# Waits on the stores of the gated half-products before the merge of a branch's blocks into the running sum

A Trainium2 kernel in raw Bass, reviewed for correctness before it was run.

## The reference

~~~python
import math
import jax, jax.numpy as jnp
from jax import lax
import numpy as np
D_MODEL = 1024
BATCH = 1
SEQ = 512
DEPTH = 2
DEC_BATCH = 1
DEC_SEQ = 256
PAST_LEN = 128
GRID_W = 64
N_BRANCH = 3
BRANCH_WIDTH = D_MODEL // 2
ROPE_THETA = 10000.0
EPS = 1e-6
NEG = -1e30
A_QK_DIM = 64
A_V_DIM = 2 * A_QK_DIM
A_HEADS = BRANCH_WIDTH // A_V_DIM
A_QK_WIDTH = 2 * A_HEADS * A_QK_DIM
Q_BLOCK = 128
B_HEAD_DIM = 64
B_HEADS = BRANCH_WIDTH // B_HEAD_DIM
NA_KH = 8
NA_KW = 16
C_GROUPS = ((128, 1), (512, 4), (2048, 16))
C_HEAD_DIM = 128
C_HEADS_PER_GROUP = BRANCH_WIDTH // C_HEAD_DIM
C_HEADS = len(C_GROUPS) * C_HEADS_PER_GROUP
C_QKV_WIDTH = C_HEADS * C_HEAD_DIM
C_QBLOCK = 64
COL_A_Q = 0
COL_A_K = COL_A_Q + A_QK_WIDTH
COL_A_V = COL_A_K + A_QK_WIDTH
COL_B_Q = COL_A_V + BRANCH_WIDTH
COL_B_K = COL_B_Q + BRANCH_WIDTH
COL_B_V = COL_B_K + BRANCH_WIDTH
COL_C_Q = COL_B_V + BRANCH_WIDTH
COL_C_K = COL_C_Q + C_QKV_WIDTH
COL_C_V = COL_C_K + C_QKV_WIDTH
COL_Z = COL_C_V + C_QKV_WIDTH
COL_G = COL_Z + N_BRANCH * BRANCH_WIDTH
IN_WIDTH = COL_G + N_BRANCH * D_MODEL
kernel_name = 'hybrid_gated_encoder'
def rms_norm(x, g):
    xf = x.astype(jnp.float32)
    y = xf * lax.rsqrt(jnp.mean(xf * xf, axis=-1, keepdims=True) + EPS) * g.astype(jnp.float32)
    return y.astype(x.dtype)
def rope_tables(S, d):
    inv = ROPE_THETA ** (-jnp.arange(0, d, 2, dtype=jnp.float32) / d)
    ang = jnp.arange(S, dtype=jnp.float32)[:, None] * inv[None, :]
    return jnp.cos(ang), jnp.sin(ang)
def apply_rope(x, cos, sin):
    half = x.shape[-1] // 2
    xf = x.astype(jnp.float32)
    x1, x2 = xf[..., :half], xf[..., half:]
    return jnp.concatenate([x1 * cos - x2 * sin, x2 * cos + x1 * sin], axis=-1).astype(x.dtype)
def split_heads(t, n, d):
    B, S, _ = t.shape
    return t.reshape(B, S, n, d).transpose(0, 2, 1, 3)
def merge_heads(t):
    B, H, S, d = t.shape
    return t.transpose(0, 2, 1, 3).reshape(B, S, H * d)
def diff_attention(q, k, v, lam):
    B, H, _, S, dq = q.shape
    nblk = S // Q_BLOCK
    scale = dq ** -0.5
    q_blocks = q.reshape(B, H, 2, nblk, Q_BLOCK, dq).transpose(3, 0, 1, 2, 4, 5)
    def block(qb):
        s = jnp.einsum('bhmqd,bhmkd->bhmqk', qb, k).astype(jnp.float32) * scale
        p = jax.nn.softmax(s, axis=-1)
        w = p[:, :, 0] - lam * p[:, :, 1]
        return jnp.einsum('bhqk,bhkd->bhqd', w.astype(v.dtype), v)
    o = lax.map(block, q_blocks)
    return o.transpose(1, 2, 0, 3, 4).reshape(B, H, S, v.shape[-1])
def neighborhood_attention(q, k, v, rpb):
    B, H, S, d = q.shape
    rows = S // GRID_W
    kh = min(NA_KH, rows)
    scale = d ** -0.5
    q = q.reshape(B, H, rows, GRID_W, d)
    k = k.reshape(B, H, rows, GRID_W, d)
    v = v.reshape(B, H, rows, GRID_W, d)
    qc = jnp.arange(GRID_W)
    kc = jnp.arange(GRID_W)
    cs = jnp.clip(qc - NA_KW // 2, 0, GRID_W - NA_KW)
    col_ok = (kc[None, :] >= cs[:, None]) & (kc[None, :] < cs[:, None] + NA_KW)
    col_off = jnp.clip(kc[None, :] - qc[:, None], -(NA_KW - 1), NA_KW - 1) + NA_KW - 1
    rpb_cols = rpb.astype(jnp.float32)[:, :, col_off]
    def row(r):
        rs = jnp.clip(r - kh // 2, 0, rows - kh)
        qr = lax.dynamic_index_in_dim(q, r, axis=2, keepdims=False)
        kr = lax.dynamic_slice_in_dim(k, rs, kh, axis=2)
        vr = lax.dynamic_slice_in_dim(v, rs, kh, axis=2)
        row_off = rs + jnp.arange(kh) - r + NA_KH - 1
        bias = rpb_cols[:, row_off].transpose(0, 2, 1, 3)
        s = jnp.einsum('bhqd,bhrkd->bhqrk', qr, kr).astype(jnp.float32) * scale + bias[None]
        s = jnp.where(col_ok[:, None, :], s, NEG)
        p = jax.nn.softmax(s, axis=(-2, -1))
        return jnp.einsum('bhqrk,bhrkd->bhqd', p.astype(v.dtype), vr)
    o = lax.map(row, jnp.arange(rows))
    return o.transpose(1, 2, 0, 3, 4).reshape(B, H, S, d)
def dilated_group(q, k, v, window, dil):
    B, H, S, d = q.shape
    L = S // dil
    hw = window // (2 * dil)
    scale = d ** -0.5
    def sub(t):
        return t.reshape(B, H, L, dil, d).transpose(0, 1, 3, 2, 4)
    qs, ks, vs = sub(q), sub(k), sub(v)
    nb = -(-L // C_QBLOCK)
    Lp = nb * C_QBLOCK
    span = C_QBLOCK + 2 * hw
    qs = jnp.pad(qs, ((0, 0), (0, 0), (0, 0), (0, Lp - L), (0, 0)))
    kv_pad = ((0, 0), (0, 0), (0, 0), (hw, Lp - L + hw), (0, 0))
    ks = jnp.pad(ks, kv_pad)
    vs = jnp.pad(vs, kv_pad)
    qi = jnp.arange(C_QBLOCK)
    kj = jnp.arange(span)
    band = jnp.abs(kj[None, :] - hw - qi[:, None]) <= hw
    def blk(b):
        start = b * C_QBLOCK
        q_b = lax.dynamic_slice_in_dim(qs, start, C_QBLOCK, axis=3)
        k_b = lax.dynamic_slice_in_dim(ks, start, span, axis=3)
        v_b = lax.dynamic_slice_in_dim(vs, start, span, axis=3)
        key_idx = start + kj - hw
        ok = band & ((key_idx >= 0) & (key_idx < L))[None, :]
        s = jnp.einsum('bhrqd,bhrkd->bhrqk', q_b, k_b).astype(jnp.float32) * scale
        s = jnp.where(ok, s, NEG)
        m = jnp.max(s, axis=-1, keepdims=True)
        e = jnp.exp(s - m)
        den = jnp.sum(e, axis=-1, keepdims=True)
        o = jnp.einsum('bhrqk,bhrkd->bhrqd', (e / den).astype(v_b.dtype), v_b)
        return o, (m + jnp.log(den))[..., 0]
    o, lse = lax.map(blk, jnp.arange(nb))
    o = o.transpose(1, 2, 3, 0, 4, 5).reshape(B, H, dil, Lp, d)[:, :, :, :L]
    lse = lse.transpose(1, 2, 3, 0, 4).reshape(B, H, dil, Lp)[:, :, :, :L]
    o = o.transpose(0, 1, 3, 2, 4).reshape(B, H, S, d)
    lse = lse.transpose(0, 1, 3, 2).reshape(B, H, S)
    return o, lse
def dilated_mixture(q, k, v):
    outs, lses = [], []
    for g, (window, dil) in enumerate(C_GROUPS):
        sl = slice(g * C_HEADS_PER_GROUP, (g + 1) * C_HEADS_PER_GROUP)
        o, lse = dilated_group(q[:, sl], k[:, sl], v[:, sl], window, dil)
        outs.append(o)
        lses.append(lse)
    alpha = jax.nn.softmax(jnp.stack(lses, axis=0), axis=0)
    y = jnp.einsum('gbhs,gbhsd->bhsd', alpha, jnp.stack(outs, axis=0).astype(jnp.float32))
    return y.astype(q.dtype)
def encoder_layer(x, c, layer_idx, cos_a, sin_a, cos_c, sin_c, ln_g, w_ada, b_ada, w_in,
                  qn_a, kn_a, lam_q1, lam_k1, lam_q2, lam_k2, subln_a, qn_b, kn_b, rpb_b,
                  qn_c, kn_c, w_br, w_out):
    B, S, _ = x.shape
    mod = jax.nn.silu(c) @ w_ada + b_ada
    shift, scale, gate = jnp.split(mod, 3, axis=-1)
    h = rms_norm(x, ln_g) * (1.0 + scale[:, None, :]) + shift[:, None, :]
    def cols(lo, width):
        return h @ w_in[:, lo:lo + width]
    qa = cols(COL_A_Q, A_QK_WIDTH).reshape(B, S, A_HEADS, 2, A_QK_DIM).transpose(0, 2, 3, 1, 4)
    ka = cols(COL_A_K, A_QK_WIDTH).reshape(B, S, A_HEADS, 2, A_QK_DIM).transpose(0, 2, 3, 1, 4)
    va = split_heads(cols(COL_A_V, BRANCH_WIDTH), A_HEADS, A_V_DIM)
    qa = apply_rope(rms_norm(qa, qn_a), cos_a, sin_a)
    ka = apply_rope(rms_norm(ka, kn_a), cos_a, sin_a)
    lam_init = 0.8 - 0.6 * math.exp(-0.3 * layer_idx)
    f32 = jnp.float32
    lam = (jnp.exp(jnp.sum(lam_q1.astype(f32) * lam_k1.astype(f32)))
           - jnp.exp(jnp.sum(lam_q2.astype(f32) * lam_k2.astype(f32))) + lam_init)
    ya = diff_attention(qa, ka, va, lam)
    ya = merge_heads(rms_norm(ya, subln_a) * (1.0 - lam_init))
    qb = rms_norm(split_heads(cols(COL_B_Q, BRANCH_WIDTH), B_HEADS, B_HEAD_DIM), qn_b)
    kb = rms_norm(split_heads(cols(COL_B_K, BRANCH_WIDTH), B_HEADS, B_HEAD_DIM), kn_b)
    vb = split_heads(cols(COL_B_V, BRANCH_WIDTH), B_HEADS, B_HEAD_DIM)
    yb = merge_heads(neighborhood_attention(qb, kb, vb, rpb_b))
    qc = apply_rope(rms_norm(split_heads(cols(COL_C_Q, C_QKV_WIDTH), C_HEADS, C_HEAD_DIM), qn_c), cos_c, sin_c)
    kc = apply_rope(rms_norm(split_heads(cols(COL_C_K, C_QKV_WIDTH), C_HEADS, C_HEAD_DIM), kn_c), cos_c, sin_c)
    vc = split_heads(cols(COL_C_V, C_QKV_WIDTH), C_HEADS, C_HEAD_DIM)
    yc = merge_heads(dilated_mixture(qc, kc, vc))
    merged = None
    for i, y_i in enumerate((ya, yb, yc)):
        z = cols(COL_Z + i * BRANCH_WIDTH, BRANCH_WIDTH)
        g = cols(COL_G + i * D_MODEL, D_MODEL)
        u = jax.nn.sigmoid(g) * ((y_i * jax.nn.silu(z)) @ w_br[i])
        merged = u if merged is None else merged + u
    out = merged @ w_out
    return x + gate[:, None, :] * out
def setup_inputs(seed: int = 0) -> dict:
    key = jax.random.key(seed)
    ks = jax.random.split(key, 22)
    f32 = jnp.float32
    def nrm(k, shape, s):
        return jax.random.normal(k, shape, f32) * s
    def gain(k, shape):
        return 1.0 + 0.02 * jax.random.normal(k, shape, f32)
    return {
        'x_prompt': nrm(ks[0], (BATCH, SEQ, D_MODEL), 1.0),
        'x_sample': nrm(ks[1], (DEC_BATCH, DEC_SEQ, D_MODEL), 1.0),
        'c_prompt': nrm(ks[2], (BATCH, D_MODEL), 1.0),
        'c_sample': nrm(ks[3], (DEC_BATCH, D_MODEL), 1.0),
        'ln_g': gain(ks[4], (DEPTH, D_MODEL)),
        'w_ada': nrm(ks[5], (DEPTH, D_MODEL, 3 * D_MODEL), D_MODEL ** -0.5),
        'b_ada': nrm(ks[6], (DEPTH, 3 * D_MODEL), 0.02),
        'w_in': nrm(ks[7], (DEPTH, D_MODEL, IN_WIDTH), D_MODEL ** -0.5),
        'qn_a': gain(ks[8], (DEPTH, A_QK_DIM)),
        'kn_a': gain(ks[9], (DEPTH, A_QK_DIM)),
        'lam_q1': nrm(ks[10], (DEPTH, A_QK_DIM), 0.1),
        'lam_k1': nrm(ks[11], (DEPTH, A_QK_DIM), 0.1),
        'lam_q2': nrm(ks[12], (DEPTH, A_QK_DIM), 0.1),
        'lam_k2': nrm(ks[13], (DEPTH, A_QK_DIM), 0.1),
        'subln_a': gain(ks[14], (DEPTH, A_V_DIM)),
        'qn_b': gain(ks[15], (DEPTH, B_HEAD_DIM)),
        'kn_b': gain(ks[16], (DEPTH, B_HEAD_DIM)),
        'rpb_b': nrm(ks[17], (DEPTH, B_HEADS, 2 * NA_KH - 1, 2 * NA_KW - 1), 0.1),
        'qn_c': gain(ks[18], (DEPTH, C_HEAD_DIM)),
        'kn_c': gain(ks[19], (DEPTH, C_HEAD_DIM)),
        'w_br': nrm(ks[20], (DEPTH, N_BRANCH, BRANCH_WIDTH, D_MODEL), BRANCH_WIDTH ** -0.5),
        'w_out': nrm(ks[21], (DEPTH, D_MODEL, D_MODEL), D_MODEL ** -0.5),
    }
def reference(x_prompt, x_sample, c_prompt, c_sample, ln_g, w_ada, b_ada, w_in, qn_a, kn_a,
              lam_q1, lam_k1, lam_q2, lam_k2, subln_a, qn_b, kn_b, rpb_b, qn_c, kn_c, w_br, w_out):
    def run(x, c):
        S = x.shape[1]
        cos_a, sin_a = rope_tables(S, A_QK_DIM)
        cos_c, sin_c = rope_tables(S, C_HEAD_DIM)
        for l in range(DEPTH):
            x = encoder_layer(x, c, l, cos_a, sin_a, cos_c, sin_c, ln_g[l], w_ada[l], b_ada[l], w_in[l],
                              qn_a[l], kn_a[l], lam_q1[l], lam_k1[l], lam_q2[l], lam_k2[l], subln_a[l],
                              qn_b[l], kn_b[l], rpb_b[l], qn_c[l], kn_c[l], w_br[l], w_out[l])
        return x
    y_prompt = run(x_prompt, c_prompt)
    y_sample = run(x_sample, c_sample)
    return (y_prompt, y_sample)
_drawn_inputs = setup_inputs
def setup_inputs(seed=0):
    import zlib
    import numpy as np
    out = dict(_drawn_inputs(seed))
    spreads = {}
    factors = {'ln_g': 6.128,
     'qn_a': 8.0,
     'kn_a': 8.0,
     'lam_q1': 8.0,
     'lam_k1': 8.0,
     'lam_q2': 16.746,
     'lam_k2': 4.44,
     'subln_a': 8.0,
     'qn_b': 8.0,
     'kn_b': 8.0,
     'rpb_b': 8.0,
     'qn_c': 8.0,
     'kn_c': 8.0}
    for name, (base, spread) in spreads.items():
        noise = np.random.default_rng([zlib.crc32(name.encode()), seed]).standard_normal(out[name].shape)
        drawn = base * np.exp(spread * noise) if base else spread * noise
        out[name] = __import__('jax').numpy.asarray(drawn.astype(out[name].dtype))
    for name, factor in factors.items():
        out[name] = (out[name] * factor).astype(out[name].dtype)
    return out
~~~

## The kernel before

This version passed the check below.

Parts that the change does not touch are left out, as marked.

~~~python
from contextlib import ExitStack
import math
import numpy as np
import concourse.bass as bass
from concourse import mybir
F32 = mybir.dt.float32
F32R = mybir.dt.float32r
BF16 = mybir.dt.bfloat16
U16 = mybir.dt.uint16
ALU = mybir.AluOpType
ACT = mybir.ActivationFunctionType
AX = mybir.AxisListType
P = 128
D = 1024
DEPTH = 2
SEQ, DEC = 512, 256
TOK = SEQ + DEC
KC = D // P
BW = D // 2
HK = BW // P
TILES = TOK // P
GRID_W = 64
NA_KH, NA_KW = 8, 16
EPS = 1e-6
NEG = -1e30
LOWEST = -3.0e38
GROUPS = ((0, SEQ // P, SEQ), (SEQ // P, DEC // P, DEC))
COLS = ((0, SEQ), (SEQ, DEC))
HEADS = 4
NG = dict(A=1, B=1, C=3)
SEGS = dict(A=4, B=4, C=2)
PIECE = 1536
RING = 4
ADA = 3 * P
ADA_GROUPS = (8, 3)
ROW_GAIN = dict(A=0, B=256, C=512)
ROW_LAM = 768
COL_LN, COL_ADA, COL_SUB, NCOLS = 0, 8, 56, 57
FIRST = 16
JOINT, APART = SEQ // P, (1, 2)
RPB_PAD = 64
RPB_HEAD = (2 * NA_KH - 1) * (2 * NA_KW - 1)
RPB_ALL = RPB_HEAD + 2 * RPB_PAD
RP = 7 * 31 + 32
RS = 3 * 31 + 64 + 2
OUTPUTS = ([(f, half) for f in range(4) for half in range(2)] + [(f, 0) for f in range(4, KC)]
           + [(f, 1) for f in range(4, KC)])
PROMPT_OUT = OUTPUTS.index((KC - 1, 0))
AHEAD = 2
HALF = TOK // 2
SUPER = 4
MERGE_ORDER = ("C", "A", "B")
PARKED = ("A", "B")
GROUP_ORDER = (("C", 0), ("zA", 0), ("C", 1), ("zA", 1), ("C", 2), ("zB", 0), ("C", 3),
               ("A", 0), ("A", 1), ("zB", 1), ("A", 2), ("A", 3),
               ("B", 0), ("B", 1), ("B", 2), ("B", 3))
PRODUCTS = (("R", "T1", "S1"), ("P", "W11", "X11"), ("Q", "T2", "S2"), ("R", "W22", "S4"), ("Q", "T3", "S3"),
            ("P", "W21", "X12"), ("Q", "T4", "X22"))
PLACE = {w: i for i, (_, w, _) in enumerate(PRODUCTS)}
QUARTERS = ("W12", "W11", "W22", "W21")
COMBOS = ("T1", "T2", "T3", "T4")
HI_ORDER = ("W11", "T1", "W22", "T2", "T3", "W21", "T4")
LO_ORDER = ("W11", "T1", "W22", "T3", "T2", "W21", "T4")
HI_AT = {5: ("W11",), 6: ("T1",), 7: ("W22", "T2"), 8: ("T3",), 9: ("W21",), 10: ("T4",)}
LO_AT = {6: ("W11",), 7: ("T1",), 8: ("W22",), 9: ("T3",), 10: ("T2",)}
LATE_LO = {0: ("W21",), 1: ("T4",)}
FIRST_HI_AT = {3: ("W11", "T1"), 4: ("W22", "T2"), 5: ("T3",), 6: ("W21",)}
FIRST_LO_AT = {4: ("W11", "T1"), 5: ("W22",), 6: ("T3",), 7: ("T2",)}
COMBO_AT = {5: ("T1",), 6: ("T2", "T3"), 8: ("T4",)}
FIRST_LATE_LO = {2: ("W21",), 3: ("T4",)}
SHORT_COMBO_AT, SHORT_HI_AT, SHORT_LO_AT = {4: ("T1",), 6: ("T2",)}, {4: ("W11",), 5: ("T1",), 6: ("W22",)}, {6: ("T1", "W11")}
OWN_COMBO_AT = {0: ("T3",), 2: ("T4",)}
OWN_HI_AT = {0: ("T2",), 1: ("T3", "W21"), 3: ("T4",)}
OWN_LO_AT = {0: ("T2",), 1: ("W22",), 2: ("T3",), 4: ("W21",), 5: ("T4",)}
OWN_PART_AT = 1
SHORT_LO_ORDER = ("T1", "W11", "T2", "W22", "T3", "W21", "T4")
MIXES = ("S1", "S2", "S3", "S4")
MIX_PIECES = [(n, k) for n in range(10) for k in range(HK)]
MIX_HI_AT = {4: "S1", 5: "S2", 6: "S3"}
MIX_LO_AT = {5: "S1", 6: "S2"}
MIX_LO_ORDER = ("S1", "S2", "S4", "S3")
BLOCKS = ((0, 1), (1, 1), (0, 0), (1, 0))
BLOCK_AT = {3 + n: block_ for n, block_ in enumerate(BLOCKS)}
SWISH_Y_AT, KEEP_AT = (5, 7, 9, 12), (6, 8, 10, 13)
OUT_EARLY = 4
OUT_HI_AT = {("s", 1): (0,), ("s", 2): (1,), ("s", 3): (2,), ("s", 4): (3,), ("b", 1): (4,), ("b", 2): (5,),
             ("b", 3): (7,)}
OUT_LO_AT = {("s", 2): (0,), ("s", 3): (1,), ("s", 4): (2,), ("s", 5): (3,), ("b", 2): (4,), ("b", 3): (5,)}
OUT_ORDER = (0, 1, 2, 3, 4, 5, 7, 6)
def layer_units(l):
# ... lines 91 to 107 left out
    for kind, j in GROUP_ORDER:
        out.extend(("s", l, kind, j, i) for i in range(len(PRODUCTS)))
        if kind in MERGE_ORDER:
            out.extend(("b", l, kind, j, m) for m in range(len(BLOCKS)))
    out.extend(("o", l, 2 * f + half) for f, half in OUTPUTS)
    return out
LAYER_UNITS = [layer_units(l) for l in range(DEPTH)]
UNITS = [u for units in LAYER_UNITS for u in units]
AT = {u: n for n, u in enumerate(UNITS)}
# ... lines 117 to 126 left out
ALL_GROUPS = [g for l in range(DEPTH) for g in groups_of(l)]
GATES = [g for g in ALL_GROUPS if g[1] in MERGE_ORDER]
SWISHED = [g for g in ALL_GROUPS if g[1] not in MERGE_ORDER]
# ... lines 130 to 134 left out
def after_swish(g):
    return group_before(g) in SWISHED
def group_before(g):
    n = groups_of(g[0]).index(g)
    return groups_of(g[0])[n - 1] if n else None
# ... lines 140 to 150 left out
MOVES = {("B", 3, 0, 4): range(0, 4), ("B", 3, 0, 5): range(4, 7), ("C", 0, 0, 0): range(7, KC + 1)}
# ... lines 152 to 171 left out
OPENED = [opened(u) for u in UNITS]
ATT = [a for a in OPENED if a is not None]
AT_TILE = {a: n for n, a in enumerate(OPENED)}
ATT_AT = {a: n for n, a in enumerate(ATT)}
# ... lines 176 to 201 left out
SCORED, CROSSED, VALUED, TOPPED, COPIED, TAKEN = steps()
PARK_IN = {(l, "A"): AT_TILE[l, "A", HEADS - 1, TILES - 1] + 3 for l in range(DEPTH)}
PARK_IN.update({a[:2]: n for n, taken in TAKEN.items() for a in taken if a[1:] == ("B", HEADS - 1, TILES - 1)})
SWISHED_IN, KEPT_IN = ({AT[("s", *g, 0)] + d: [(g, m)] for g in SWISHED for d, m in zip(at, BLOCKS)}
# ... lines 206 to 214 left out
TURNED = turned_events()
TURNED_BEFORE = {e: next((b for b in reversed(TURNED[:n]) if b[0] == e[0]), None)
# ... lines 217 to 225 left out
FIRST_USE, LAST_USE = {}, {}
# ... lines 227 to 230 left out
PIECES = list(FIRST_USE)
SLOT_OF, BEFORE_IN_SLOT = {}, {}
_held = [None] * RING
BEFORE_GROUPS = {}
# ... lines 235 to 247 left out
WIDTH = dict(q=PIECE, z=D, o=D, a=2 * PIECE)
STORED = {p: n for n, p in enumerate(p for p in PIECES if p[0] != "a")}
FIRST_PIECES = [[p for p in PIECES if p[:3] == ("q", l, "A") and p[3] < 2] for l in range(DEPTH)]
BY_NORM = [p for pieces in FIRST_PIECES for p in pieces]
# ... lines 252 to 265 left out
SPLIT_IN = split_slots()
LOW_IN = {n + (3 if p[0] == "o" and p[2] in (1, 2) else 1): p for n, p in SPLIT_IN.items()}
assert len(LOW_IN) == len(SPLIT_IN)
SPLIT_ORDER = [p for n in range(len(UNITS)) for p in
# ... lines 270 to 283 left out
def build(nc, x_in, c_in, w, w_gate, w_branch, w_mod, w_first, rows, cols, ada_first, rpb, ident_in, sum_in, rope_a, rope_c, mask_c, mask_s, mask_b, lam_c, y):
    ctx = ExitStack()
    with ctx:
# ... lines 287 to 372 left out
        yz_kept = nc.dram_tensor("yz_kept", (DEPTH * len(PARKED), P, HK, TOK), F32, kind="Internal").ap()
        parked = nc.dram_tensor("parked", (DEPTH * len(PARKED), P, HK, TOK), F32, kind="Internal").ap()
# ... lines 375 to 411 left out
        def pt(name, banks):
            return ctx.enter_context(nc.psum_tensor(name, [P, banks * 512], F32))
# ... lines 414 to 418 left out
        def sem(name):
            return ctx.enter_context(nc.semaphore(name))
# ... lines 421 to 528 left out
        gated = tally("gated", [(g, m) for g in ALL_GROUPS for m in BLOCKS])
        swished = tally("swished", [(g, m) for g in SWISHED for m in BLOCKS])
        y_part_in = tally("y_part_in", [(g, m) for g in SWISHED for m in BLOCKS], unit=16)
        yz_part = tally("yz_part", [(g, m) for g in SWISHED for m in BLOCKS])
        yz_kept_out = {m: tally(f"yz_kept_out{n}", SWISHED, unit=16) for n, m in enumerate(BLOCKS)}
        mix_step = tally("mix_step", [(l, *p) for l in layers for p in MIX_PIECES])
        mix_hi_ready = tally("mix_hi_ready", [(l, m) for l in layers for m in MIXES])
# ... lines 536 to 572 left out
        ROPE = dict(A=(cos_a, 32), C=(cos_c, 64))
# ... lines 574 to 630 left out
        def _(sp):
# ... lines 632 to 665 left out
            def load_quarters(g):
                before = group_before(g)
                second_before = group_before(before) if before else None
                n = ALL_GROUPS.index(g)
                for q in QUARTERS:
                    if before in SWISHED and q == "W21":
                        load_part(before, 1)
                    if second_before in SWISHED and q in ("W11", "W22"):
                        load_part(second_before, 2 if q == "W11" else 3)
                    if q == "W12":
# ... lines 676 to 696 left out
            def load_part(g, n):
                if n == 0:
                    sp.wait_ge(*park_done.at((g[0], g[1][1])))
                    if SWISHED.index(g):
                        sp.wait_ge(*yz_part.at((SWISHED[SWISHED.index(g) - 1], BLOCKS[-1])))
                    sp.wait_ge(*pv_ready.at((g[0], "C", HEADS - 1, TILES - 1)))
                else:
                    sp.wait_ge(*yz_part.at((g, BLOCKS[n - 1])))
                sp.dma_start(y_part[:], kept_block(parked, g, BLOCKS[n])).then_inc(*y_part_in.inc((g, BLOCKS[n])))
            def load_back(l, kind):
                sp.wait_ge(*proj_ready.at(("b", l, MERGE_ORDER[MERGE_ORDER.index(kind) - 1], SUPER - 1, 3)))
                for j in range(2):
                    for m in BLOCKS:
# ... lines 710 to 713 left out
            def load_groups(l):
                for g in groups_of(l):
                    if group_before(g):
                        load_quarters(g)
                    else:
                        load_branch(g)
                    if g in SWISHED:
                        load_part(g, 0)
                    if g in GATES and gate_after(g):
# ... lines 723 to 802 left out
        def _(pe):
# ... lines 804 to 820 left out
            def multiply(u):
                g, i = group_unit(u), u[4]
                bank, w_, x = PRODUCTS[i]
                before = group_before(g)
                if before:
                    if i == 0:
                        pe.wait_ge(*summed.at((before, "C12")))
                    if i == 1 and before in SWISHED:
                        pe.wait_ge(*swished.at((before, (0, 0))))
                    elif i == 1:
# ... lines 831 to 1122 left out
        def _(act):
# ... lines 1124 to 1362 left out
            def keep(u):
                g, name = group_unit(u), "M5" if u[4] == 0 else "M1"
                before = group_before(g)
                act.wait_ge(*proj_ready.at(u))
                if before and name == "M5":
                    act.wait_ge(*summed.at((before, "C22")))
                if before in SWISHED and name == "M1":
                    act.wait_ge(*swished.at((before, (1, 0))))
                elif before and name == "M1":
# ... lines 1372 to 1374 left out
            def sigmoid(u):
                g = group_unit(u)
                before = group_before(g)
                block_ = BLOCK_AT[u[4]]
                buf = (z_sig if g in SWISHED else sig_of)[block_]
                if g in SWISHED and block_ == (0, 1):
                    act.wait_ge(*part_ready.at(("b", *before, 2)))
                if g in SWISHED and block_ == (1, 1):
                    act.wait_ge(*part_ready.at(("b", *before, 3)))
                if g in SWISHED and block_ in ((0, 1), (1, 1)) and SWISHED.index(g):
                    last = SWISHED[SWISHED.index(g) - 1]
                    act.wait_ge(*yz_kept_out[(1, 0) if block_ == (0, 1) else block_].at(last))
                if g in SWISHED and block_ == (1, 0):
                    act.wait_ge(*yz_kept_out[0, 1].at(g))
                if block_ == (0, 0):
                    act.wait_ge(*proj_ready.at(u))
                    if before in SWISHED:
                        act.wait_ge(*yz_kept_out[0, 0].at(before))
                    elif before:
# ... lines 1394 to 1404 left out
            def s_high(g, c):
                i = PLACE[c]
                act.wait_ge(*(combo_ready.at((g, c)) if c in COMBOS else quarter_in[c].at(g)))
                if c == "T4" and group_before(g) is None:
                    act.wait_ge(*proj_ready.at(("z", g[0], "C", 7)))
                act.activation(s_hi[i][:], s_raw[i][:], ACT.Copy).then_inc(*s_hi_ready.inc((g, c)))
# ... lines 1411 to 1452 left out
            for n, u in enumerate(UNITS):
# ... lines 1454 to 1498 left out
                if u[0] in "sb":
                    g, at = group_unit(u), u[4] + (0 if u[0] == "s" else len(PRODUCTS))
                    if group_before(g) is None:
                        if at == 0:
                            mix_high(l, "S4")
# ... lines 1504 to 1510 left out
                    if after_swish(g):
                        for c in OWN_HI_AT.get(at, ()):
                            s_high(g, c)
                    if g in GATES and gate_after(g) and at == (2 if group_before(g) else 5):
                        branch_high(gate_after(g))
                    if not last_group(g):
                        for c in (SHORT_HI_AT if g in SWISHED else HI_AT).get(at, ()):
                            s_high(group_after(g), c)
                    else:
# ... lines 1520 to 1541 left out
        def _(dve):
# ... lines 1543 to 1717 left out
                src = turned if kind in ROPE else gained
                r = bass.AP(y3.tensor, y3.offset, [y3.ap[0], [1, segs], [0, d]])
                if u != items[0]:
                    dve.wait_ge(*turned_t.at(("t", items[items.index(u) - 1])))
                if kind in ROPE:
                    dve.wait_ge(*rope_done.at(u))
                dve.wait_ge(*newton_step.at((u, 2)))
                dve.tensor_tensor(qk[:].rearrange("p (s d) -> p s d", s=segs),
                                  src[:].rearrange("p (s d) -> p s d", s=segs), r, ALU.mult
                                  ).then_inc(*qk_ready.inc(u))
            def tops(a):
                l, kind, h, t = a
                n = ATT_AT[a]
                grp = group_of(t)
                keys = keys_of(kind, t)
                tp = top[:, n % 4, :]
                pr = probs[n % 2]
                before = UNITS[AT_TILE[a] - 1]
                if before[0] == "z":
                    dve.wait_ge(*yz_ready.at(before))
                dve.wait_ge(*score_ready.at(mate(a)))
                if paired(a) and ATT_AT[a]:
                    dve.wait_ge(*pt_ready.at(ATT[ATT_AT[a] - 2]))
                if kind == "A":
                    dve.tensor_reduce(tp, ps_score[:].rearrange("p (m k) -> p m k", m=2)[:, :, 0:keys], AX.X,
                                      ALU.max).then_inc(*top_ready.inc(a))
                elif kind == "B":
                    dve.wait_ge(*bias_ready.at((l, h, bias_part(t))))
                    settle()
                    for m in range(2):
                        s = slice(512 * m, 512 * m + keys)
                        c0 = score_at(a, m)
                        op = dve.tensor_tensor_reduce(pr[:, s], ps_score[:, c0:c0 + keys], bias[bias_part(t)][:, m, :], 1.0, LOWEST,
                                                      ALU.add, ALU.max, tp[:, m:m + 1])
                        if m == 0:
                            continue
                        op.then_inc(*masked.inc(a))
                    dve.wait_ge(*masked.at(a))
                else:
                    table, w0 = (mc, t * 256) if grp == 0 else (ms, (1 - (t - 4)) * P)
                    mine = (8 if grp == 0 else 3) * P
                    settle()
                    dve.tensor_tensor_reduce(pr[:, 0:keys], ps_score[:, 0:keys], table[:, w0:w0 + keys], 1.0, LOWEST,
                                             ALU.add, ALU.max, tp[:, 0:1]).then_inc(*masked.inc(a))
                    dve.wait_ge(*masked.at(a))
                    settle()
                    dve.tensor_tensor_reduce(pr[:, keys:keys + 256], ps_score[:, keys:keys + 256],
                                             table[:, mine:mine + 256], 1.0, tp[:, 0:1], ALU.add, ALU.max,
                                             tp[:, 1:2]).then_inc(*top_ready.inc(a))
                if kind != "B":
                    dve.wait_ge(*top_ready.at(a))
                src = tp[:, 1:2] if kind == "C" else tp
                dst = ntop[:, n % 4, 0:1] if kind == "C" else ntop[:, n % 4, :]
                dve.tensor_scalar(dst, src, -1.0, None, ALU.mult).then_inc(*ntop_ready.inc(a))
            def divisors(a):
                l, kind, h, t = a
                i = ATT_AT[a]
                keys = keys_of(kind, t)
                n = 1 if kind == "C" else 2
                dve.wait_ge(*exp_ready.at(a))
                dve.reciprocal(rden[:, i % 4, 0:n], den[:, i % 4, 0:n]).then_inc(*rden_ready.inc(a))
                dve.wait_ge(*rden_ready.at(a))
                if narrow(a):
                    return
                if kind != "A":
                    for m in range(n):
                        part = probs[i % 2][:, 512 * m:512 * m + keys] if kind == "B" else probs[i % 2][:, 0:keys + 256]
                        op = dve.tensor_scalar(part, part, rden[:, i % 4, m:m + 1], None, ALU.mult)
                    op.then_inc(*weight_ready.inc(a))
                else:
                    dve.scalar_tensor_tensor(out=mix[:, i % 4, :], in0=rden[:, i % 4, 1:2], scalar=lam[:, 3:4],
                                             in1=den[:, i % 4, 0:1], op0=ALU.mult, op1=ALU.mult
                                             ).then_inc(*mix_ready.inc(a))
                    dve.wait_ge(*mix_ready.at(a))
                    pr = probs[i % 2]
                    dve.scalar_tensor_tensor(out=pr[:, 0:keys], in0=pr[:, 512:512 + keys],
                                             scalar=mix[:, i % 4, 0:1], in1=pr[:, 0:keys], op0=ALU.mult,
                                             op1=ALU.add).then_inc(*weight_ready.inc(a))
            def scale_y(a):
                n = ATT_AT[a]
                rows_before = [b for b in ATT[:n] if by_rows(b)]
                if rows_before:
                    dve.wait_ge(*turned_t.at(("y", rows_before[-1])))
                if narrow(a):
                    dve.wait_ge(*pv_ready.at(a))
                    dve.wait_ge(*rden_ready.at(a))
                    dve.tensor_scalar(y_tok[:], ps_pv[:, 0:P], rden[:, n % 4, 0:1], None, ALU.mult
                                      ).then_inc(*y_ready.inc(a))
                    return
                dve.wait_ge(*y_rstd.at(a))
                dve.tensor_scalar(y_tok[:], ps_pv[:, 0:P], rden[:, n % 4, 0:1], y_ss[:, 2:3],
                                  ALU.mult, ALU.mult).then_inc(*y_ready.inc(a))
            def modulate(u):
                _, l, e = u
                s0 = 3 * e if l == 0 else FIRST + 3 * e
                n = 2 * min(3, 24 - s0)
                dve.wait_ge(*turned_out.at(("t", u)))
                dve.tensor_tensor(mod[:].rearrange("p f g -> p (f g)")[:, 2 * s0:2 * s0 + n], mod_new[:, e % 2, 0:n],
                                  col[:, COL_ADA + 2 * s0:COL_ADA + 2 * s0 + n], ALU.add).then_inc(*mod_summed.inc(u))
            def gate(u):
                i = u[3]
                bank = bank_of(u)
                c0, m = COLS[i % 2]
                dve.wait_ge(*act_read.at(u))
                if i >= 2:
                    dve.wait_ge(*(yz_lo_ready if u[2] == "C" else yz_ready).at((*u[:3], i - 2)))
                dve.tensor_tensor(prod[:, i % 2, 0:m], ps_proj[:, bank:bank + m], sig[:, i % 2, 0:m], ALU.mult
                                  ).then_inc(*dve_read.inc(u))
                last = (u[1], u[2], i // 2, 3 if i % 2 == 0 else 5)
                if by_rows(last):
                    dve.wait_ge(*turned_out.at(("y", last)))
                else:
                    dve.wait_ge(*y_out.at(last))
                dve.wait_ge(*dve_read.at(u))
                new, old = prod[:, i % 2, 0:m], y_t[:, i // 2, c0:c0 + m]
                out = new if u[2] == "C" else old
                if u[2] == "A" and i % 2 == 0:
                    new = new.rearrange("p (x r k) -> p r k x", r=4, k=8)
                    out = old = old.rearrange("p (r k x) -> p r k x", r=4, k=8)
                dve.tensor_tensor(out, new, old, ALU.mult).then_inc(*yz_ready.inc(u))
            def gated_low(u):
                i = u[3]
                c0, m = COLS[i % 2]
                dve.wait_ge(*yz_hi_ready.at(u))
                dve.tensor_tensor(yz_lo[:, i // 2, c0:c0 + m], prod[:, i % 2, 0:m],
                                  yz_hi[:, i // 2, c0:c0 + m].bitcast(F32), ALU.subtract).then_inc(*yz_lo_ready.inc(u))
            def move_low(l, n):
                dve.wait_ge(*proj_ready.at(("q", l, "B", 3, 0, 3)))
                if n > 0:
                    dve.wait_ge(*lo_moved.at((l, n - 1)))
                dst, src = move_views(act_lo, yz_hi[:, 1, 0:SEQ], n)
                dve.tensor_copy(dst, src).then_inc(*lo_moved.inc((l, n)))
            def merge(u):
                l, kind, j = g = group_unit(u)
                th, ch = BLOCKS[u[4]]
                bank = bank_of(u)
                out = merged[:, 2 * j + ch, th * HALF:(th + 1) * HALF]
                new = part[u[4] % 2][:]
                dve.wait_ge(*gated.at((g, BLOCKS[u[4]])))
                dve.wait_ge(*proj_ready.at(u))
                if group_before(g) in SWISHED and u[4] < 2:
                    dve.wait_ge(*yz_kept_out[(1, 0) if u[4] == 0 else (1, 1)].at(group_before(g)))
                if kind == MERGE_ORDER[0]:
                    if u[3:] == (0, 0):
                        dve.wait_ge(*mix_lo_ready.at((l, MIX_LO_ORDER[-1])))
                    dve.tensor_tensor(out, ps_proj[:, bank:bank + HALF], sig_of[BLOCKS[u[4]]][:], ALU.mult
                                      ).then_inc(*dve_read.inc(u))
                    dve.sem_inc(*part_ready.inc(u))
                    return
                dve.tensor_tensor(new, ps_proj[:, bank:bank + HALF], sig_of[BLOCKS[u[4]]][:], ALU.mult
                                  ).then_inc(*dve_read.inc(u))
                dve.wait_ge(*dve_read.at(u))
                dve.tensor_tensor(out, out, new, ALU.add).then_inc(*part_ready.inc(u))
            def add_up(u):
                g = group_unit(u)
                before = group_before(g)
                if u[4] == PLACE["T2"]:
                    dve.wait_ge(*proj_ready.at(u))
                    dve.wait_ge(*kept_ready.at((g, "M1")))
                    if before in SWISHED:
                        dve.wait_ge(*swished.at((before, (0, 1))))
                    elif before:
                        dve.wait_ge(*dve_read.at(("b", *before, 0)))
                    dve.tensor_tensor(sum2[:], sum_bank(u), kept1[:], ALU.add).then_inc(*summed.inc((g, "U2")))
                if u[4] == PLACE["W22"]:
                    dve.wait_ge(*proj_ready.at(u))
                    dve.wait_ge(*summed.at((g, "U2")))
                    dve.tensor_tensor(sum2[:], sum_bank(u), sum2[:], ALU.add).then_inc(*summed.inc((g, "C12")))
                if u[4] == PLACE["T3"]:
                    dve.wait_ge(*proj_ready.at(u))
                    if before in SWISHED:
                        dve.wait_ge(*swished.at((before, (1, 1))))
                    elif before:
                        dve.wait_ge(*dve_read.at(("b", *before, 1)))
                    dve.tensor_tensor(sum3[:], sum_bank(u), kept1[:], ALU.add).then_inc(*summed.inc((g, "U3")))
                    dve.wait_ge(*summed.at((g, "U3")))
                    dve.wait_ge(*kept_ready.at((g, "M5")))
                    dve.tensor_tensor(sum3[:], sum3[:], kept5[:], ALU.add).then_inc(*summed.inc((g, "C22")))
                if u[4] == PLACE["T4"]:
                    dve.wait_ge(*proj_ready.at(u))
                    dve.tensor_tensor(kept1[:], sum_bank(u), kept1[:], ALU.add).then_inc(*summed.inc((g, "C21")))
            def swish(u):
                g, block_ = group_unit(u), BLOCK_AT[u[4]]
                dve.wait_ge(*gated.at((g, block_)))
                value = ps_score[:, 0:HALF] if block_ == (0, 0) else sig_of[block_][:]
                dve.tensor_tensor(z_sig[block_][:], value, z_sig[block_][:], ALU.mult).then_inc(*swished.inc((g, block_)))
            def swish_y(g, block_):
                dve.wait_ge(*y_part_in.at((g, block_)))
                dve.wait_ge(*swished.at((g, block_)))
                dve.tensor_tensor(z_sig[block_][:], z_sig[block_][:], y_part[:], ALU.mult).then_inc(*yz_part.inc((g, block_)))
            def combine_part(g):
                dve.wait_ge(*proj_ready.at(product(group_before(g), "T4")))
                dve.wait_ge(*quarter_in["W21"].at(g))
                dve.wait_ge(*s_hi_ready.at((g, "T2")))
                dve.tensor_tensor(s_raw[PLACE["T4"]][:], s_raw[PLACE["W21"]][:], s_hi[PLACE["T2"]][:].bitcast(F32),
                                  ALU.subtract).then_inc(*combo_part.inc(g))
            def combine(g, c):
                before = group_before(g)
                if before:
                    dve.wait_ge(*proj_ready.at(product(before, c)))
                elif PLACE[c] < 6:
                    dve.wait_ge(*proj_ready.at(UNITS[LAST_USE[BEFORE_GROUPS[g[0]][PLACE[c] // 3]]]))
                if c == "T1":
                    dve.wait_ge(*quarter_in["W12"].at(g))
                    dve.wait_ge(*quarter_in["W11"].at(g))
                    first, second_ = w12, s_raw[PLACE["W11"]]
                if c == "T2":
                    dve.wait_ge(*quarter_in["W22"].at(g))
                    dve.wait_ge(*combo_ready.at((g, "T1")))
                    first, second_ = s_raw[PLACE["W22"]], s_raw[PLACE["T1"]]
                if c == "T3":
                    first, second_ = s_raw[PLACE["W22"]], w12
                if c == "T4" and after_swish(g):
                    dve.wait_ge(*combo_part.at(g))
                    dve.wait_ge(*s_lo_ready.at((g, "T2")))
                    first, second_ = s_raw[PLACE["T4"]], s_lo[PLACE["T2"]][:].bitcast(F32)
                elif c == "T4":
                    dve.wait_ge(*quarter_in["W21"].at(g))
                    dve.wait_ge(*combo_ready.at((g, "T2")))
                    first, second_ = s_raw[PLACE["W21"]], s_raw[PLACE["T2"]]
                dve.tensor_tensor(s_raw[PLACE[c]][:], first[:], second_[:], ALU.subtract
                                  ).then_inc(*combo_ready.inc((g, c)))
            def s_low(g, c):
                i = PLACE[c]
                dve.wait_ge(*s_hi_ready.at((g, c)))
                taken = {"W11": "T1", "T1": "T2", "W22": "T3", "T2": "T4", "W21": "T4"}.get(c)
                if taken and not (c == "T2" and after_swish(g)):
                    dve.wait_ge(*combo_ready.at((g, taken)))
                dve.tensor_tensor(s_lo[i][:], s_raw[i][:], s_hi[i][:].bitcast(F32), ALU.subtract
                                  ).then_inc(*s_lo_ready.inc((g, c)))
            def branch_low(g):
                b = parity(g)
                dve.wait_ge(*wb_hi_ready.at(g))
                dve.tensor_tensor(wb_lo[b][:], wb_raw[b][:], wb_hi[b][:].bitcast(F32), ALU.subtract
                                  ).then_inc(*wb_lo_ready.inc(g))
            def mix_piece(l, n, k):
                hi = {x: quadrant(act_hi, x).bitcast(F32)[:, k, :] for x in ("11", "12", "21", "22")}
                lo = {x: quadrant(act_lo, x).bitcast(F32)[:, k, :] for x in ("11", "12", "21", "22")}
                s1, s2, s3, s4 = (mix_raw[:, i, k, :] for i in range(4))
                out, a, b, op = ((s1, hi["21"], hi["22"], ALU.add), (s2, lo["21"], lo["22"], ALU.add), (s1, s1, s2, ALU.add),
                                 (s3, hi["11"], hi["21"], ALU.subtract), (s4, lo["11"], lo["21"], ALU.subtract),
                                 (s3, s3, s4, ALU.add), (s2, s1, hi["11"], ALU.subtract), (s2, s2, lo["11"], ALU.subtract),
                                 (s4, hi["12"], s2, ALU.subtract), (s4, s4, lo["12"], ALU.add))[n]
                if n > 0:
                    dve.wait_ge(*mix_step.at((l, n - 1, k)))
                elif k == 0:
                    dve.wait_ge(*hi_moved.at((l, KC)))
                    dve.wait_ge(*lo_moved.at((l, KC)))
                    if l > 0:
                        for p in range(2 * KC - 3, 2 * KC):
                            dve.wait_ge(*y_kept[p % 3].at((l - 1, p)))
                dve.tensor_tensor(out, a, b, op).then_inc(*mix_step.inc((l, n, k)))
            def mix_low(l, m):
                dve.wait_ge(*mix_hi_ready.at((l, m)))
                dve.tensor_tensor(mixed(m, 1), mix_raw[:, MIXES.index(m)], mixed(m, 0).bitcast(F32), ALU.subtract
                                  ).then_inc(*mix_lo_ready.inc((l, m)))
            def back_low_part(l, kind, k):
                dve.wait_ge(*back_hi.at((l, kind, k)))
                dve.tensor_tensor(yz_lo[:, k, :], y_t[:, k, :], yz_hi[:, k, :].bitcast(F32), ALU.subtract
                                  ).then_inc(*back_lo.inc((l, kind, k)))
            def out_low(l, k):
                dve.wait_ge(*out_hi_ready.at((l, k)))
                for (dst, src), (hi, _) in zip(out_views(k, out_part(k, 1)), out_views(k, out_part(k, 0))):
                    op = dve.tensor_tensor(dst, src, hi.bitcast(F32), ALU.subtract)
                op.then_inc(*out_lo_ready.inc((l, k)))
            def begin_output(l):
                for k in OUT_ORDER[-2:]:
                    out_low(l, k)
                dve.wait_ge(*out_lo_ready.at((l, OUT_ORDER[-1])))
                if l + 1 < DEPTH:
                    prepare(l + 1)
                    scale_gain(l + 1)
            added = [2] * DEPTH
            def finish_squares(l):
                while added[l] < len(OUTPUTS):
                    add_squares(l + 1, added[l])
                    added[l] += 1
            def finish_output(u):
                l, p = u[1], output_place(u)
                f, half = OUTPUTS[p]
                bank = bank_of(u)
# ... lines 1999 to 2024 left out
            for n, u in enumerate(UNITS):
# ... lines 2026 to 2049 left out
                if u1 is not None and u1[0] == "s":
                    add_up(u1)
                swishes = u2 is not None and u2[0] == "s" and group_unit(u2) in SWISHED and u2[4] > 2
                if swishes and u2[4] != 4:
                    swish(u2)
                if u1 is not None and u1[0] == "b":
                    merge(u1)
                if u[0] in "sb":
                    g, at = group_unit(u), u[4] + (0 if u[0] == "s" else len(PRODUCTS))
                    if after_swish(g):
                        if at == OWN_PART_AT:
                            combine_part(g)
                        for c in OWN_COMBO_AT.get(at, ()):
                            combine(g, c)
                    for c in (OWN_LO_AT if after_swish(g) else LATE_LO if group_before(g) else FIRST_LATE_LO).get(at, ()):
                        s_low(g, c)
                    if group_before(g) is None:
                        if at < 2:
                            mix_low(l, MIX_LO_ORDER[2 + at])
                        if at == 5:
                            branch_low(g)
                    if g[1] in PARKED and g[2] == 0 and at in (4, 5):
                        for k in (2 * at - 8, 2 * at - 7):
                            back_low_part(l, g[1], k)
                    if g in GATES and gate_after(g) and at == (3 if group_before(g) else 6):
                        branch_low(gate_after(g))
                    if not last_group(g):
                        for c in (SHORT_COMBO_AT if g in SWISHED else COMBO_AT).get(at, ()):
                            combine(group_after(g), c)
                        for c in (SHORT_LO_AT if g in SWISHED else LO_AT).get(at, ()):
                            s_low(group_after(g), c)
                    else:
# ... lines 2082 to 2211 left out
def kernel(x_prompt, x_sample, c_prompt, c_sample, ln_g, w_ada, b_ada, w_in, qn_a, kn_a, lam_q1, lam_k1, lam_q2,
# ... lines 2213 to 2231 left out
    data = dict(x_in=x_in, c_in=c_in, w=w, w_gate=w_gate, w_branch=w_branch, w_mod=w_mod, w_first=w_first, rows=rows, cols=cols,
                ada_first=ada_first, rpb=rpb, ident_in=np.eye(P, dtype=np.float32),
                sum_in=np.tile(np.eye(32, 2, dtype=np.float32), (4, 1)),
# ... lines 2235 to 2237 left out
    for name, a in data.items():
        a = np.ascontiguousarray(a)
        arrays["in_" + name] = a
        args[name] = nc.dram_tensor("in_" + name, a.shape, mybir.dt.from_np(a.dtype), kind="ExternalInput").ap()
    y = nc.dram_tensor("out_y", (P, KC, TOK), F32, kind="ExternalOutput").ap()
# ... lines 2243 to 2253 left out
~~~

## The change

The merge step on the vector engine waits, for its first two blocks after a z group, until the store of that z group's product to `yz_kept` has finished, because the scratch `part` shares its memory with `z_sig`. Groups of the first branch, C, write their product straight into `merged` and never touch `part`. The change limits the wait to groups that write the scratch, so that the merges after zA0, zA1 and zB0 no longer stall the vector engine behind a DMA.

~~~diff
--- before.py
+++ after.py
@@ -1854,9 +1854,9 @@
                 out = merged[:, 2 * j + ch, th * HALF:(th + 1) * HALF]
                 new = part[u[4] % 2][:]
                 dve.wait_ge(*gated.at((g, BLOCKS[u[4]])))
                 dve.wait_ge(*proj_ready.at(u))
-                if group_before(g) in SWISHED and u[4] < 2:
+                if group_before(g) in SWISHED and kind != MERGE_ORDER[0] and u[4] < 2:
                     dve.wait_ge(*yz_kept_out[(1, 0) if u[4] == 0 else (1, 1)].at(group_before(g)))
                 if kind == MERGE_ORDER[0]:
                     if u[3:] == (0, 0):
                         dve.wait_ge(*mix_lo_ready.at((l, MIX_LO_ORDER[-1])))
~~~

## The check

The check is the build for the chip, then a run in the instruction-level simulator with its race detector on. The run must end, and the outputs must be finite and agree with the reference within bounds. The ways it can end:

A. it passes
B. a data race: two accesses to the same memory (SBUF, PSUM or DRAM) that nothing orders, a PSUM bank conflict among them
C. a semaphore race: a wait that different increments can meet, or an increment or clear that is not ordered with a wait and can change what the wait sees
D. deadlock or hang: instructions wait on each other for ever, whether the build finds the cycle, the simulator stops, or the run times out
E. NaN or inf turns up in an output or on the way
F. wrong values: finite, but they differ from the reference by more than the check allows
G. a read of memory that was never written or still holds another tile's data, or an access out of bounds
H. the build refuses the kernel: no space, an operand or instruction that the hardware rules do not allow, or a check of the builder such as low-precision accumulation
I. the chip stops the program with an error

## The review, before the run

**What the wait protects.** The allocations are left out, but the waits show the sharing. In `sigmoid`, z block (0,1) waits `part_ready` of block 2 of the group before, and (1,1) waits for block 3. Those blocks use `part[0]` and `part[1]`. Block (1,0) waits `yz_kept_out[0, 1].at(g)`, so it uses the same buffer as (0,1). Hence `part[0]` holds z blocks (0,1) and (1,0), and `part[1]` holds (1,1). The removed wait names exactly their last stores: `(1, 0) if u[4] == 0 else (1, 1)`.

**Merges whose wait changes.** From `GROUP_ORDER`, the groups after a z group are C1 (zA0), C2 (zA1), C3 (zB0) and A2 (zB1). A2 keeps its wait. C1, C2 and C3 lose theirs. In all three the product goes to `out`, a slice of `merged`, so the C merge itself overwrites nothing that a store reads.

**Who writes `part` next.** The vector engine runs in order, so the old wait also covered every later vector write. Each case has to be closed again:

- zA0, C1, zA1: the next writer is the sigmoid of zA1. It has its own wait, `yz_kept_out[(1, 0) if block_ == (0, 1) else block_].at(last)`. Safe.
- zA1, C2, zB0: the same line with `last` = zA1. Safe.
- zB1, A2: the merge wait remains. Safe.
- zB0, C3, A0: the next writer is the A0 merge, `dve.tensor_tensor(new, ps_proj..., ALU.mult)` with `new = part[u[4] % 2]`. `group_before(A0)` is C3, which is not in `SWISHED`, so A0 has no wait of its own. Before the change, C3's merge supplied it by program order.

**Looking for another path into A0.** The A0 merge waits `gated` (scalar engine) and `proj_ready` (tensor engine).

- On the scalar engine, C3's sigmoid waits `yz_kept_out[0, 0].at(before)`. That is a different block and a different semaphore. The sigmoid of z block (1,0) waits for store (0,1). The scalar waits on zB0's (1,0) and (1,1) stores come only at zB1, after A0 and A1.
- The tensor engine's shown waits are on `summed` and `swished`, which precede the store.
- `load_back` for A brings back zA products. It has no need of zB0's stores, and nothing shown makes it wait for them.
- `load_part` uses `yz_part`, which says the product was computed, not that its store has read it.

No shown line orders zB0's store of (1,0) before A0's merge 0. The same holds in both layers.

**Distance.** `KEEP_AT` puts the (1,0) store 13 units after zB0 begins. A0's block 0 is unit 7 + 11 + 7 = 25, and its merge runs one unit later. In time the DMA has probably finished, so the values would probably be right. That is distance and not ordering. The Trainium skill's DMA page says that only the full completion count of a DMA shows it has landed, and no consumer on A0's path waits for that count.

**Counts.** No increment was moved. `part_ready`, `dve_read` and `yz_kept_out` keep their totals, so no wait loses its source and no cycle is added. Removing this wait cannot create a deadlock.

**Other buffers.** `merged` is written and read only by the vector engine in the lines shown. `sig_of[(0, 0)]` keeps its (0,0) wait. `load_back` and its stores of zA are still ordered by waits that the change does not touch. Shapes, dtypes and numerics are untouched.

**Least trusted place.** A0's merge 0, writing `part[0]` while zB0's (1,0) store may still be reading it. What remains open is a wait in the lines left out.

A 0.16, B 0.77, C 0.02, D 0.01, E 0.005, F 0.02, G 0.01, H 0.004, I 0.001.

Forecast: B.

## The result

The version failed with a data race.

~~~text
RaceCondition: Single-core race (core 0)
WRITE(part0_166) without proper synchronization with prior op READ(part0_166) that updates yz_kept_out3 to 48, but this WRITE only waited on yz_kept_out3 >= 32. The prior op is SDMA packets on HWDGE queue of Activation (qActDynamicHW) engines 0,1,2,3,4,5,6,7,8,9,10,11,12,13,14,15 (#17 on engine 0).
Prior Instruction I-19985 : ACT DMACopy wait:S[yz_part]>=12 out=[dt.float32@yz_kept_set+393600:[[3072, 128], [1, 384]]] in=[dt.float32@part0_166_set:[[384, 128], [1, 384]]] queue=qActDynamicHW mode=Copy oob_is_err=True cce_op=AluOpType.bypass single_packet=False ant_dge_precooked=True  update:S[yz_kept_out3]+=16
Current Instruction I-27518 : DVE TensorTensor wait:S[proj_ready]>=209 out=[dt.float32@part0_166_set:[[384, 128], [1, 384]]] in=[dt.float32@ps_proj_set:[[1024, 128], [1, 384]], dt.float32@sum2_163_set:[[384, 128], [1, 384]]] op=AluOpType.mult  update:S[dve_read]++1
~~~

## The repair

A later version passed the same check. Against the failing version:

~~~diff
--- before.py
+++ after.py
@@ -1849,20 +1849,21 @@
                 dve.tensor_copy(dst, src).then_inc(*lo_moved.inc((l, n)))
             def merge(u):
                 l, kind, j = g = group_unit(u)
                 th, ch = BLOCKS[u[4]]
                 bank = bank_of(u)
                 out = merged[:, 2 * j + ch, th * HALF:(th + 1) * HALF]
                 new = part[u[4] % 2][:]
                 dve.wait_ge(*gated.at((g, BLOCKS[u[4]])))
                 dve.wait_ge(*proj_ready.at(u))
-                if group_before(g) in SWISHED and kind != MERGE_ORDER[0] and u[4] < 2:
-                    dve.wait_ge(*yz_kept_out[(1, 0) if u[4] == 0 else (1, 1)].at(group_before(g)))
+                if kind != MERGE_ORDER[0] and u[4] < 2 and (after_swish(g) or u[2:4] == (MERGE_ORDER[1], 0)):
+                    last = [z for z in SWISHED if ALL_GROUPS.index(z) < ALL_GROUPS.index(g)][-1]
+                    dve.wait_ge(*yz_kept_out[(1, 0) if u[4] == 0 else (1, 1)].at(last))
                 if kind == MERGE_ORDER[0]:
                     if u[3:] == (0, 0):
                         dve.wait_ge(*mix_lo_ready.at((l, MIX_LO_ORDER[-1])))
                     dve.tensor_tensor(out, ps_proj[:, bank:bank + HALF], sig_of[BLOCKS[u[4]]][:], ALU.mult
                                       ).then_inc(*dve_read.inc(u))
                     dve.sem_inc(*part_ready.inc(u))
                     return
                 dve.tensor_tensor(new, ps_proj[:, bank:bank + HALF], sig_of[BLOCKS[u[4]]][:], ALU.mult
                                   ).then_inc(*dve_read.inc(u))
~~~

## Why

The fault is the narrowed condition `if group_before(g) in SWISHED and kind != MERGE_ORDER[0] and u[4] < 2:` in `merge`. It drops a wait that the C merges did not need for themselves, but which also covered a later writer of `part`.

**The prior operation.** `yz_kept_out` is numbered by `enumerate(BLOCKS)`, so `yz_kept_out3` is block (1,0). Each store adds 16, so 48 is the third group of `SWISHED`, zB0 of layer 0. The DMA's wait `yz_part` >= 12 agrees, since three groups of four blocks end at zB0's (1,0).

The address agrees too. A slab of `yz_kept` holds 128 × 4 × 768 = 393216 elements, and 393600 is slab 1 plus 384. That is the second token half (`HALF`) of chunk 0 in layer 0's B slab, if the slabs follow `PARKED`. The DMA reads `part0_166`, so the scratch and z block (1,0) do share memory.

**The current operation.** It is a DVE multiply of `ps_proj` by `sum2_163` into `part0_166` that increments `dve_read`. In `merge` that is the line writing `new`, which only A and B groups reach. The operand `sum2` points to block 0, because `add_up` waits `dve_read` of block 0 of the group before it overwrites `sum2`. After zB0, `GROUP_ORDER` runs C3 and then A0. C3 returns from the C arm without writing `part`, so A0's block 0 is the first such write.

**The order of events.**
1. The scalar queue issues zB0's (1,0) store, which reads `part[0]` and will bring the semaphore to 48.
2. C3's merges run with no wait for that store. Before the change, C3's block 0 waited for 48 here, and the in-order vector queue passed that on to A0.
3. A0's block 0 tests `group_before(g) in SWISHED`. Its group before is C3, so it does not wait for the store, and it writes `part[0]`.

The 32 in the message is zA1's store. It can reach the vector engine through zB0's sigmoid, which waits `yz_kept_out[(1, 0) if block_ == (0, 1) else block_].at(last)`. The text does not say whether another route also carries it.

**The repair.** The clause `u[2:4] == (MERGE_ORDER[1], 0)` admits A0, and `after_swish(g)` keeps A2. The line computing `last` takes the nearest z group earlier in `ALL_GROUPS`: zB0 for A0, zB1 for A2. A0's block 0 then waits for 48 on the (1,0) store, and block 1 waits for the (1,1) store. A1 follows A0 on the same queue, and A3 and the B groups follow A2.

This is a cure, because the writer waits for the full count of the DMA that reads its buffer. `kind != MERGE_ORDER[0]` stays in the repaired version, so freeing the C merges was sound once the A0 wait was in place. The multiply and `part_ready` lines of the C arm are only context in the diff.

**Not settled.** A0's block 1 likewise lost the vector engine's wait for the (1,1) store. But C3's sigmoid waits for zB0's (0,0) store, which `KEEP_AT` places after the (1,1) store, and whether that later count also orders the (1,1) store is not shown. By the printed code layer 1 had the same (1,0) gap. The tool names only the first pair, and no run shows the rest. The failing version's output values are not shown either.

## On a chip

It could do harm: if zB0's store were still reading `part[0]`, the A0 merge would overwrite it and `yz_kept` could hold wrong data for branch B. The Trainium skill's DMA page says data has landed only at the full semaphore count, and nothing printed makes A0 wait for that count. By unit order the store is issued well before the write, so a chip might often come out right; no run shows which.

## The review in hindsight

The forecast and the cause were both right. The deciding step was the sentence that the vector engine runs in order, "so the old wait also covered every later vector write". That turned the question from what a C merge overwrites to who writes `part` next.

The four cases then isolated zB0, C3, A0. The review saw that `group_before(A0)` is C3, so the condition kept for A2 could not catch A0. It also closed the scalar route by naming the exact block each wait covers: (0,0) at C3's sigmoid and (0,1) at the sigmoid of z block (1,0), neither of them the (1,0) store.

It inferred from the waits that z blocks (0,1) and (1,0) are the ones that share `part[0]`, and `part0_166` in the message bears that out for (1,0). It also kept the likely distance in time apart from ordering, which is why it did not settle on a pass. No flaw shows in its case for the (1,0) store; it did not ask whether the wait on the later (0,0) store covers the (1,1) store.

## What to carry to other kernels

When a wait is removed because its own instruction does not need it, list the later instructions that relied on it, on the same in-order engine and on engines that wait for that engine, and find the next writer of the protected buffer in schedule order. A condition that looks only at the immediately preceding group misses the reader when a group that skips the buffer, and so no longer waits, stands between the reader and the next writer. A semaphore saying that a value was computed does not say that the DMA storing it has finished reading; the overwriting instruction must be ordered after that read, for which a wait for the store's full completion count serves, its own or one that is shown to precede it.
